# A change to a kernel

A Trainium2 kernel in Tile for eight cores. Each change is traced through the code before it is run; then its result is given, and at the end why.

## The inputs

From the reference program:

~~~python
D_MODEL = 1024
BATCH = 1
SEQ = 256
DEPTH = 1
DEC_BATCH = 1
DEC_SEQ = 512
PAST_LEN = 128
HEAD_DIM = 64
N_Q_HEADS = 8
N_KV_HEADS = 2
GQA_GROUP = N_Q_HEADS // N_KV_HEADS
ATTN_WIDTH = N_Q_HEADS * HEAD_DIM
KV_WIDTH = N_KV_HEADS * HEAD_DIM
WINDOW = 128
BLOCK = 128
ROPE_DIM = HEAD_DIM // 4
ROPE_THETA = 500000.0
HYENA_WIDTH = D_MODEL // 2
HYENA_ORDER = 2
SHORT_CONV = 3
FILTER_EMB = 33
FILTER_HIDDEN = 64
N_DIRS = 2
FILTER_OUT = N_DIRS * HYENA_ORDER * HYENA_WIDTH
DECAY_PCT_SHORT = 0.3
DECAY_PCT_LONG = 1.5
DECAY_TARGET = 1e-2
DECAY_SHIFT = 0.05
D_FF = 4 * D_MODEL
NORM_EPS = 1e-6
Q_END = ATTN_WIDTH
K_END = Q_END + KV_WIDTH
V_END = K_END + KV_WIDTH
HY_END = V_END + (HYENA_ORDER + 1) * HYENA_WIDTH
IN_PROJ_WIDTH = HY_END + 2 * D_MODEL
NEG_INF = -1e30
kernel_name = 'hybrid_swa_hyena_adaln_encoder'
~~~

The reference program's inputs, by name, type and shape, before any split over the cores:

~~~text
x_prompt: bfloat16 [1, 256, 1024]
x_sample: bfloat16 [1, 512, 1024]
c_prompt: bfloat16 [1, 1024]
c_sample: bfloat16 [1, 1024]
w_ada: bfloat16 [1, 1024, 6144]
b_ada: bfloat16 [1, 6144]
norm1_g: bfloat16 [1, 1024]
w_in: bfloat16 [1, 1024, 4352]
attn_sink: bfloat16 [1, 8]
conv_w: bfloat16 [1, 3, 1536]
conv_b: bfloat16 [1, 1536]
filt_w1: bfloat16 [1, 33, 64]
filt_b1: bfloat16 [1, 64]
filt_freq1: bfloat16 [1, 64]
filt_w2: bfloat16 [1, 64, 64]
filt_b2: bfloat16 [1, 64]
filt_freq2: bfloat16 [1, 64]
filt_w3: bfloat16 [1, 64, 2048]
hyena_bias: bfloat16 [1, 2, 512]
w_attn_o: bfloat16 [1, 512, 1024]
w_hyena_o: bfloat16 [1, 512, 1024]
w_out: bfloat16 [1, 1024, 1024]
norm2_g: bfloat16 [1, 1024]
w_up: bfloat16 [1, 1024, 4096]
w_down: bfloat16 [1, 4096, 1024]
w_ada_final: bfloat16 [1024, 2048]
b_ada_final: bfloat16 [2048]
final_g: bfloat16 [1024]
~~~

## The kernel

This version passes the check below. Parts that the changes do not touch are left out, as marked.

~~~python
import math
from contextlib import ExitStack
import numpy as np
import ml_dtypes
from concourse import mybir, bass
from concourse.libnrt import PhysicalAddress, get_dma_mask_from_physical, logical_to_physical_core_id
FP = mybir.dt.float32
BF = mybir.dt.bfloat16
ACT = mybir.ActivationFunctionType
ALU = mybir.AluOpType
AX = mybir.AxisListType
ALLC = ("core_a", "core_b", "hbm")
G = [list(range(8))]
EPS = 1e-6
def bc(ap, dim, n):
    shp = list(ap.shape)
    shp[dim] = n
    return ap.broadcast_to(shp)
def input_shard_spec():
    return {
        "c_sample": (None, ALLC),
        "c_prompt": (None, ALLC),
        "w_ada": (None, ALLC, None),
        "w_ada_final": (ALLC, None),
        "w_up": (None, None, ALLC),
        "w_down": (None, ALLC, None),
    }
# ... lines 28 to 34 left out
    def part(a):
        return np.ascontiguousarray(a.reshape(4, 128, -1).transpose(1, 0, 2))
    fwd = np.stack([part(c[perm]), part(s[perm])], axis=1)
    inv = np.stack([part(c.T), part(s.T)], axis=1)
    def zfeat(L):
        tt = np.linspace(0.0, 1.0, L, dtype=np.float32)[:, None]
        w = (2.0 * math.pi * np.arange(L, dtype=np.float32)[:, None] / L).astype(np.float32)
        fr = np.linspace(1e-4, 15, 16, dtype=np.float32)[None, :]
        return np.concatenate([tt, np.cos(fr * w), -np.sin(fr * w)], axis=-1), tt
# ... lines 44 to 58 left out
    ident = np.eye(128, dtype=np.float32)
    qi = np.arange(128)[:, None]
    kj = np.arange(128)[None, :]
    mprev = np.where(kj >= qi, 0.0, -1e30)
    mnext = np.where(kj <= qi, 0.0, -1e30)
# ... lines 64 to 70 left out
def kernel(tc, ins, outs):
    nc = tc.nc
    T = _tables()
# ... lines 74 to 79 left out
    V, A, P, PE, S = nc.vector, nc.scalar, nc.gpsimd, nc.tensor, nc.sync
    SEQ = ((0, 0, 512), (1, 512, 256))
    def after(inst, other):
        tc.add_manual_dep(inst.ins, other.ins.name, mybir.DependencyInfo(mybir.DependencyClass.Sync, mybir.DependencyReason.DATA))
    ET = mybir.EngineType
    with ExitStack() as top, ExitStack() as stack:
# ... lines 86 to 91 left out
        pa_ = stack.enter_context(tc.psum_pool(name="pat", bufs=3))
        def st(shape, dt, name):
            return sb.tile(shape, dt, name=name)
        def s1(shape, dt, name):
            return pool1.tile(shape, dt, name=name)
        cT = st([128, 2], BF, "cT")
        wada = pool1.tile([128, 2048], BF, name="wada", tag="wa")
        xw = pool1.tile([128, 6, 1024], BF, name="xw", tag="xw")
        xin = [xw[:, i] for i in range(6)]
        misc = st([128, 512], BF, "misc")
        ident, mprev, mnext, swap = (misc[:, 128 * i:128 * i + 128] for i in range(4))
# ... lines 103 to 117 left out
        wG = s1([128, 8, 256], BF, "wG")
# ... lines 119 to 123 left out
        def xload(i, E):
            src = ins["x_sample"][0][128 * i:128 * i + 128] if i < 4 else ins["x_prompt"][0][128 * (i - 4):128 * (i - 3)]
            return E.dma_start(out=xin[i], in_=src)
# ... lines 127 to 139 left out
        P.dma_start(out=vrow[0:48, :], in_=ins["b_ada"].rearrange("o (g p) -> (o g) p", p=128))
        P.dma_start(out=vrow[48:56, :], in_=ins["norm1_g"].rearrange("o (g p) -> (o g) p", p=128))
# ... lines 142 to 144 left out
        HY = 768
# ... lines 146 to 187 left out
        warm = st([128, 1], FP, "warm")
        A.activation(warm[:], epst[:], ACT.Silu)
        m1a = st([128, 8, 32], FP, "m1a")
        m2a = s1([128, 8, 96], FP, "m2a")
        GT = st([128, 8, 2, 96], BF, "GT")
        AH = st([128, 8, 96], BF, "AH")
        cc = stack.enter_context(tc.collective(replica_groups=G, shared_outs=[m1a[:], m2a[:], GT[:], AH[:]], sems=5))
        sems = list(cc.sems)
        def send(cc, sem, dst, src, **kw):
            inc = cc.remote_dma_broadcast_einops(dst, src, remote_sem=sem, **kw)
            cc.wait_inc(sem, inc, acquire=[dst])
        AG = dict(repeat="R p f -> S p R f")
        A2A = dict(rearrange="R p S c -> S p R c")
        cs = st([128, 2], BF, "cs")
        def mods_send(w, n, al, sem, E):
            ps = pt.tile([128, n, 2], FP, name="mp", tag="t")
            for j in range(n):
                PE.matmul(ps[:, j], w[:, 128 * j:128 * j + 128], cs[:], start=True, stop=True)
            mine = st([128, 2 * n], FP, al.name + "m")
            cp = (V.tensor_copy if E is V else A.copy)(mine[:], ps[:].rearrange("p n c -> p (n c)"))
            send(cc, sem, al[:], mine[:], **AG)
            return cp
        def mods_sum(n, al):
            res = st([128, n, 2], FP, al.name + "s")
            V.tensor_reduce(res[:].rearrange("p n c -> p (n c)"), al[:].rearrange("p r f -> p f r"), AX.X, ALU.add)
            return res
        def bc2(ap):
            return bc(ap.unsqueeze(2), 2, 2)
# ... lines 216 to 219 left out
        def square(i, E, sl=slice(0, 1024), acc=None):
            sqj = wk.tile([128, 1024], BF, name="sqj", tag="sqj", bufs=2)
            acc = ssq[i] if acc is None else acc
            if E is V:
                V.scalar_tensor_tensor(sqj[:, sl], xin[i][:, sl], 1.0, xin[i][:, sl], ALU.mult, ALU.mult, accum_out=acc[:])
            else:
                A.activation(sqj[:, sl], xin[i][:, sl], ACT.Square, accum_out=acc[:])
        def scale_a(i):
            V.tensor_scalar(ssq[i][:], ssq[i][:], 1.0 / 1024, EPS, ALU.mult, ALU.add)
            P.tensor_tensor(rs1[i][:], ssq[i][:], mhalf[:], ALU.pow)
        def scale_b(i):
            V.tensor_scalar(xin[i], xin[i], rs1[i][:], None, ALU.mult)
        def flip(i):
            for k in range(8):
                o = xp[k // 2][:, k % 2, 128 * i:128 * i + 128] if i < 4 else xp[4 + k // 4][:, k % 4, 128 * (i - 4):128 * (i - 3)]
                PE.transpose(o, xin[i][:, 128 * k:128 * k + 128], ident)
        h = s1([128, 8, 768], BF, "h")
        def modulate(sq, k, E):
            t0, n = SEQ[sq][1:]
            src = xp[k // 2][:, k % 2, :] if sq == 0 else xp[4 + k // 4][:, k % 4, :]
            if E is V:
                V.tensor_scalar(h[:, k, t0:t0 + n], src, a1[:, k, sq:sq + 1], m1[:, k, sq:sq + 1], ALU.mult, ALU.add)
            else:
                A.activation(h[:, k, t0:t0 + n], src, ACT.Identity, scale=a1[:, k, sq:sq + 1], bias=m1[:, k, sq:sq + 1])
        MAGIC = 12582912.0
        HV = (slice(0, 384), slice(384, 768))
        fu = s1([64, 768], FP, "fu")
        fr = s1([64, 768], FP, "fr")
        def fpre(pairs):
            res = []
            for sl in HV:
                ps = pa_.tile([64, 384], FP, name="fp", tag="a")
                for i, (lhs, rhs) in enumerate(pairs):
                    PE.matmul(ps[:], lhs, rhs[:, sl], start=(i == 0), stop=(i == len(pairs) - 1))
                res.append(ps)
            return res
        def farg(ps, bi):
            for sl, p in zip(HV, ps):
                A.activation(fu[:, sl], p[:], ACT.Identity, scale=fs[:, bi + 1:bi + 2], bias=fb[:, bi:bi + 1])
        def fred(hv=HV, E=V):
            for sl in hv:
                E.tensor_scalar(fr[:, sl], fu[:, sl], MAGIC, MAGIC, ALU.add, ALU.subtract)
                E.tensor_tensor(fu[:, sl], fu[:, sl], fr[:, sl], ALU.subtract)
        def fsin(o, hv=HV):
            for sl in hv:
                A.activation(o[:, sl], fu[:, sl], ACT.Sin, scale=2 * math.pi * (1 - 2e-7))
        def proj(w, sq, order=range(8), late=False):
            t0, n = SEQ[sq][1:]
            ps = (pa_ if late else pt).tile([128, 512], FP, name="pj", tag="a" if late else "t")
            for i, k in enumerate(order):
                PE.matmul(ps[:, 0:n], w[:, k], h[:, k, t0:t0 + n], start=(i == 0), stop=(i == 7))
            return ps[:, 0:n]
        A.activation(cs[:], cT[:], ACT.Silu)
        square(0, A)
# ... lines 274 to 277 left out
        hot = pt.tile([128, 512], FP, name="hot", tag="t")
        for b in range(4):
            xp[b] = (px if b < 3 else pa_).tile([128, 2, 512], BF, name="xpa", tag="x" if b < 3 else "a")
        for _ in range(6):
            PE.matmul(hot[:], ident, misc[:], start=True, stop=True)
        scale_b(0)
        scale_a(2)
        scale_b(1)
        cp = mods_send(wada, 16, m1a, sems[0], V)
        after(gated, cp)
        flip(0)
        flip(1)
# ... lines 290 to 300 left out
        V.tensor_tensor(ssq[3][:], ssq[3][:], ssqh[:], ALU.add)
        scale_a(3)
        farg(f1, 0)
        vp = pt.tile([128, 56], BF, name="vp", tag="t")
        PE.transpose(vp[:], vrow[0:56, :], ident[0:56, 0:56])
        vec = st([128, 88], FP, "vec")
        scale_b(3)
        V.tensor_copy(vec[:, 0:56], vp[:])
        flip(3)
        h1 = s1([64, 768], FP, "fh1")
        fred(HV[:1], P)
        m1 = mods_sum(16, m1a)
        V.tensor_tensor(m1[:], m1[:], bc2(vec[:, 0:16]), ALU.add)
        a1 = st([128, 8, 2], FP, "a1")
        V.scalar_tensor_tensor(a1[:], m1[:, 8:16], 1.0, bc2(vec[:, 48:56]), ALU.add, ALU.mult)
        h1h = s1([64, 768], BF, "h1h")
        h1l = s1([64, 768], BF, "h1l")
        KO = (2, 0, 3, 1, 4, 5, 6, 7)
        for k in KO:
            modulate(0, k, A if k in (0, 1, 6) else V)
        pA0 = proj(wA, 0, KO)
        cvp = pa_.tile([128, 8], BF, name="cvp", tag="a")
        PE.transpose(cvp[0:64, 0:4], cvr[:, 0, :], ident[0:4, 0:4])
        PE.transpose(cvp[64:128, 0:4], cvr[:, 2, :], ident[0:4, 0:4])
        PE.transpose(cvp[:, 4:8], cvr[:, 0:2, :].rearrange("t g c -> t (g c)"), ident[0:4, 0:4])
        pC0 = proj(wC, 0)
        square(5, A)
        fred(HV[1:], V)
# ... lines 329 to 347 left out
        for b in range(2):
            xp[4 + b] = px.tile([128, 4, 256], BF, name="xpb", tag="x")
# ... lines 350 to 352 left out
        for i in range(3):
            V.tensor_scalar(dg[:, i], ident, cv[:, i:i + 1], None, ALU.mult)
        fred()
        h2f = s1([64, 768], BF, "fh2")
        KP = (0, 4, 1, 5, 2, 6, 3, 7)
        for k in KP:
            modulate(1, k, V if k > 3 else A)
        fsin(h2f)
        pB0 = proj(wB, 0)
        uB = s1([128, 768], BF, "uB")
        A.copy(uB[:, 0:512], pB0)
        A.activation(warm[0:64], h2f[:, 0:1], ACT.Exp)
        ah = st([128, 8, 96], BF, "ah")
        cC = s1([128, 770], BF, "cC")
        pr = slice(64, 128)
        def conv_c(a, n):
            d = cC[pr, a:a + n]
            A.activation(d, uC[pr, a + 1:a + 1 + n], ACT.Identity, scale=cv[pr, 5:6], bias=cv[pr, 7:8])
            V.scalar_tensor_tensor(d, uC[pr, a:a + n], cv[pr, 4:5], d, ALU.mult, ALU.add)
            V.scalar_tensor_tensor(d, uC[pr, a + 2:a + 2 + n], cv[pr, 6:7], d, ALU.mult, ALU.add)
        taps = pool1.tile([128, 6, 256], BF, name="taps", tag="wa")
        def tap(j2):
            ps = pa_.tile([128, 2, 256], FP, name="tp", tag="a")
            for jj in range(2):
                j = 2 * j2 + jj
                PE.matmul(ps[:, jj], h2f[:, 128 * j:128 * j + 128], w3pm[:].rearrange("h a b -> h (a b)"), start=True, stop=True)
            V.tensor_tensor(taps[:, 2 * j2:2 * j2 + 2].rearrange("p j (g c) -> p j g c", c=64),
                            ps[:].rearrange("p j (g c) -> p j g c", c=64),
                            bc(dec[:, 2 * j2:2 * j2 + 2].unsqueeze(2), 2, 4), ALU.mult)
        xv = s1([128, 6, 128], BF, "xv")
        def conv_mm(js):
            xvp = px.tile([128, 4, 128], FP, name="xvp", tag="x")
            a, b_ = js[0], js[-1] + 1
            for j in js:
                for i in range(3):
                    b = 256 * (j % 2) + j // 2 + i if j < 4 else 514 + 128 * (j - 4) + i
                    src = uA[:, b:b + 256 - j // 2:2] if j < 4 else uA[:, b:b + 128]
                    PE.matmul(xvp[:, j - a], src, dg[:, i], start=(i == 0), stop=(i == 2))
            V.tensor_tensor(xv[:, a:b_].rearrange("p j (g c) -> p j g c", g=2), xvp[:, 0:b_ - a].rearrange("p j (g c) -> p j g c", g=2),
                            bc(cbr[:, 0:3:2, :].unsqueeze(1), 1, b_ - a), ALU.add)
        hb = [wk.tile([128, 128], FP, name="hb", tag="hb") for _ in range(2)]
# ... lines 394 to 409 left out
        O = [st([96, 7, 512], BF, f"O{i}") for i in range(2)]
        for o in O:
            P.memset(o[:], 0.0)
        wad2 = pool1.tile([128, 6144], BF, name="wad2", tag="xw")
        S.dma_start(out=wad2[:, 0:2048], in_=ins["w_ada"][0][:, 2048:4096])
        S.dma_start(out=wad2[:, 2048:4096], in_=ins["w_ada"][0][:, 4096:6144])
        S.dma_start(out=wad2[:, 4096:6144], in_=ins["w_ada_final"][:, :])
        S.dma_start(out=wo[0:64], in_=ins["w_attn_o"][0].rearrange("(r p) n -> p r n", p=64))
        S.dma_start(out=wo[64:128], in_=ins["w_hyena_o"][0].rearrange("(r p) n -> p r n", p=64))
        S.dma_start(out=x96[0:64, :], in_=ins["x_sample"][0][bass.ds(pid * 64, 64), :])
        S.dma_start(out=x96[64:96, :], in_=ins["x_prompt"][0][bass.ds(pid * 32, 32), :])
        wout_l = []
        for i in range(2):
            wout_l.append(S.dma_start(out=wout[:, 4 * i:4 * i + 4], in_=ins["w_out"][0][512 * i:512 * i + 512].rearrange("(k p) n -> p k n", p=128)))
        spec = s1([128, 2, 6, 128], BF, "spec")
        def spectra(s0, nj, nk, j0, k0, N):
            for cs_ in (1, 0):
                ps = px.tile([128, 512], FP, name="sp", tag="x")
                for kc in range(nk):
                    for j in range(nj):
                        PE.matmul(ps[:, 128 * kc:128 * kc + 128], fwdT[:, cs_, j, 128 * kc:128 * kc + 128],
                                  taps[:, j0 + j, 128 * cs_:128 * cs_ + 128], start=(j == 0), stop=(j == nj - 1))
                src = ps[:, 0:128 * nk].rearrange("p (k c) -> p k c", c=128)
                if cs_:
                    A.activation(spec[:, 1, k0:k0 + nk], src, ACT.Copy, scale=2.0 / N)
                else:
                    V.scalar_tensor_tensor(spec[:, 0, k0:k0 + nk], src, 2.0 / N, bc(hb[s0][:].unsqueeze(1), 1, nk), ALU.mult, ALU.add)
        def forward(rhs):
            U = []
            for c_ in range(2):
                u = px.tile([128, 6, 64], FP, name="U", tag="x")
                for kc in range(6):
                    nj, j0, kk = (4, 0, kc) if kc < 4 else (2, 4, kc - 4)
                    for j in range(nj):
                        PE.matmul(u[:, kc], fwdT[:, c_, j, 128 * kk:128 * kk + 128], rhs(j0 + j),
                                  start=(j == 0), stop=(j == nj - 1))
                U.append(u)
            return U
        def multiply(U, o):
            t1 = wk.tile([128, 2, 6, 64], BF, name="t1", tag="t1")
            t2 = wk.tile([128, 2, 6, 64], BF, name="t2", tag="t2")
            Y = wk.tile([128, 2, 6, 64], BF, name="Y", tag="Y")
            for c_ in range(2):
                V.tensor_tensor(t1[:, c_], U[c_][:], spec[:, 0, :, 64 * o:64 * o + 64], ALU.mult)
                V.tensor_tensor(t2[:, c_], U[c_][:], spec[:, 1, :, 64 * o:64 * o + 64], ALU.mult)
            V.tensor_tensor(Y[:, 0], t1[:, 0], t2[:, 1], ALU.subtract)
            V.tensor_tensor(Y[:, 1], t1[:, 1], t2[:, 0], ALU.add)
            return Y
        qT = s1([64, 768], BF, "qT")
        kT = s1([64, 768], BF, "kT")
        swt = s1([128, 768], BF, "swt")
        def swap_mm(sq):
            t0, n = SEQ[sq][1:]
            sw = pt.tile([128, 512], FP, name="sw", tag="t")
            PE.matmul(sw[:, 0:n], swap, uB[:, t0:t0 + n], start=True, stop=True)
            return sw[:, 0:n]
        def rotate(sq, sw):
            t0, n = SEQ[sq][1:]
            sl = slice(t0, t0 + n)
            V.tensor_tensor(swt[:, sl], sw, rope[:, 1, sl], ALU.mult)
            V.tensor_tensor(uB[:, sl], uB[:, sl], rope[:, 0, sl], ALU.mult)
            V.tensor_tensor(qT[:, sl], uB[0:64, sl], swt[0:64, sl], ALU.add)
            V.tensor_tensor(kT[:, sl], uB[64:128, sl], swt[64:128, sl], ALU.add)
        att = {}
        def blocks_of(i):
            lo, hi = (0, 4) if i < 4 else (4, 6)
            return [b for b in (i - 1, i, i + 1) if lo <= b < hi]
        def att_a(i):
            bl = blocks_of(i)
            w = 128 * len(bl)
            sc = pa_.tile([128, 512], FP, name="sc", tag="a")
            for bi, b in enumerate(bl):
                o = sc[:, 128 * bi:128 * bi + 128]
                PE.matmul(o, qT[:, 128 * i:128 * i + 128], kT[:, 128 * b:128 * b + 128], start=True, stop=(b == i))
                if b != i:
                    PE.matmul(o, ident, mprev if b < i else mnext, start=False, stop=True)
            mx = wk.tile([128, 1], FP, name="mx", tag="mx", bufs=4)
            V.tensor_reduce(mx[:], sc[:, 0:w], AX.X, ALU.max)
            nm = wk.tile([128, 1], FP, name="nm", tag="nm", bufs=4)
            V.tensor_scalar(nm[:], mx[:], -0.125, nsink[:], ALU.mult, ALU.min)
            e = wk.tile([128, 384], BF, name="e", tag="e", bufs=4)
            esum = wk.tile([128, 1], FP, name="esum", tag="esum", bufs=4)
            A.activation(e[:, 0:w], sc[:, 0:w], ACT.Exp, bias=nm[:], scale=0.125, accum_out=esum[:])
            es = wk.tile([128, 1], FP, name="es", tag="es", bufs=4)
            A.activation(es[:], nm[:], ACT.Exp, bias=sink_f[:])
            att[i] = (sc, e, es, esum, bl, w)
        def att_b(i):
            sc, e, es, esum, bl, w = att[i]
            V.tensor_tensor(es[:], es[:], esum[:], ALU.add)
            V.reciprocal(es[:], es[:])
            V.tensor_scalar(e[:, 0:w], e[:, 0:w], es[:], None, ALU.mult)
        def att_c(i):
            sc, e, es, esum, bl, w = att[i]
            ep = sc[:].bitcast(BF)[:, 0:384]
            for bi in range(len(bl)):
                PE.transpose(ep[:, 128 * bi:128 * bi + 128], e[:, 128 * bi:128 * bi + 128], ident)
            eT = wk.tile([128, 384], BF, name="eT", tag="eT", bufs=4)
            A.copy(eT[:, 0:w], ep[:, 0:w])
            att[i] += (eT,)
        def att_d(i):
            sc, e, es, esum, bl, w, eT = att[i]
            oc = sc[0:64, 384:512]
            for bi, b in enumerate(bl):
                PE.matmul(oc, vT[:, b], eT[:, 128 * bi:128 * bi + 128], start=(bi == 0), stop=(bi == len(bl) - 1))
            if i < 4:
                A.copy(ah[0:64, 2 * i:2 * i + 2, 0:64], oc.rearrange("p (s c) -> p s c", c=64))
            else:
                A.copy(ah[0:64, 4 * (i - 4):4 * (i - 3), 64:96], oc.rearrange("p (s c) -> p s c", c=32))
        gt = [wk.tile([128, 8, 96], BF, name="g", tag="g") for _ in range(2)]
        def gate(q, sq):
            ps = proj(wG[:, :, 128 * q:128 * q + 128], sq, late=q == 1)
            CSq = (slice(0, 64), slice(64, 96))[sq]
            A.activation(gt[q][:, :, CSq], ps.rearrange("p (s c) -> p s c", s=8), ACT.Tanh, scale=0.5)
        def gate_send(q):
            ts = V.tensor_scalar(gt[q][:], gt[q][:], 0.5, 0.5, ALU.mult, ALU.add)
            send(cc, sems[3 + q], GT[:, :, q], gt[q][:], **A2A)
            return ts
        vT = s1([128, 6, 64], BF, "vT")
        def flip_v(js):
            vtp = pt.tile([128, 4, 64], BF, name="vtp", tag="t")
            for i, j in enumerate(js):
                b = 1 + 128 * j if j < 4 else 515 + 128 * (j - 4)
                PE.transpose(vtp[:, i], uC[0:64, b:b + 128], ident[0:64, 0:64])
            A.copy(vT[:, js[0]:js[-1] + 1], vtp[:, 0:len(js)])
        sw0 = swap_mm(0)
        rotate(0, sw0)
# ... lines 536 to 542 left out
        spectra(1, 2, 2, 4, 4, 512)
        vp2 = pt.tile([128, 32], BF, name="vp2", tag="t")
        PE.transpose(vp2[:], vrow2[:], ident[0:32, 0:32])
        U0 = forward(lambda j: xv[:, j, 64:128])
        Y0 = multiply(U0, 0)
        V.tensor_copy(vec[:, 56:88], vp2[:])
        att_a(0)
        att_a(1)
        att_a(2)
        yp = px.tile([128, 6, 64], FP, name="yp", tag="x")
        for j in range(6):
            cols = slice(256 * (j % 2) + (j // 2 if j < 4 else 0), 256 * (j % 2) + 256, 2)
            ks = [(c_, kc) for kc in range(4 if j < 4 else 2) for c_ in range(2)]
            for i, (c_, kc) in enumerate(ks):
                PE.matmul(yp[:, j], invT[:, c_, kc, cols], Y0[:, c_, kc if j < 4 else kc + 4], start=(i == 0), stop=(i == len(ks) - 1))
        z1 = s1([128, 6, 64], BF, "z1")
        V.tensor_tensor(z1[:], yp[:], xv[:, :, 0:64], ALU.mult)
        gate(0, 1)
        att_b(0)
        att_b(1)
        att_b(2)
        U1 = forward(lambda j: z1[:, j])
        Y1 = multiply(U1, 1)
        att_c(0)
        att_c(1)
        att_c(2)
        att_d(0)
        att_d(1)
        att_d(2)
        att_a(3)
        att_a(4)
        att_a(5)
        cp2 = mods_send(wad2, 48, m2a, sems[1], A)
        after(wout_l[1], cp2)
        zp = [px.tile([128, 512], FP, name="zp", tag="x") for _ in range(2)]
        for i in range(8):
            PE.matmul(zp[0][64:128, :], Y1[:, i % 2, i // 2], invT[:, i % 2, i // 2, :], start=(i == 0), stop=(i == 7))
        for i in range(4):
            PE.matmul(zp[1][64:128, 0:256], Y1[:, i % 2, 4 + i // 2], invT[:, i % 2, i // 2, 0:512:2], start=(i == 0), stop=(i == 3))
        att_b(3)
# ... lines 583 to 586 left out
        att_c(5)
        V.tensor_tensor(ah[64:128, :, 0:64], zp[0][64:128, :].rearrange("p (s c) -> p s c", c=64),
                        cC[64:128, 0:512].rearrange("p (s c) -> p s c", c=64), ALU.mult)
        V.tensor_tensor(ah[64:128, :, 64:96], zp[1][64:128, 0:256].rearrange("p (s c) -> p s c", c=32),
                        cC[64:128, 514:770].rearrange("p (s c) -> p s c", c=32), ALU.mult)
        gate(0, 0)
        att_d(3)
        att_d(4)
        att_d(5)
        send(cc, sems[2], AH[:], ah[:], **A2A)
        gate_send(0)
        xrp = pa_.tile([128, 8, 96], BF, name="xrp", tag="a")
        for k in range(8):
            PE.transpose(xrp[:, k], x96[:, 128 * k:128 * k + 128], ident[0:96, 0:96])
        gate(1, 0)
        m2 = mods_sum(48, m2a)
        V.tensor_tensor(m2[:, 0:32], m2[:, 0:32], bc2(vec[:, 16:48]), ALU.add)
        V.tensor_tensor(m2[:, 32:48], m2[:, 32:48], bc2(vec[:, 72:88]), ALU.add)
        for o, gcol in ((16, 56), (40, 64)):
            V.tensor_scalar(m2[:, o:o + 8], m2[:, o:o + 8], 1.0, None, ALU.add)
            V.tensor_tensor(m2[:, o:o + 8], m2[:, o:o + 8], bc2(vec[:, gcol:gcol + 8]), ALU.mult)
        m2b = st([128, 48, 2], BF, "m2b")
        V.tensor_copy(m2b[:], m2[:])
        mga = st([128, 8, 2], FP, "mga")
        V.tensor_tensor(mga[:], m2[:, 0:8], m2[:, 16:24], ALU.mult)
        mk = st([2, 4], FP, "mk")
        V.tensor_scalar(mk[:, 0:2], ident[0:2, 0:2], 1.0 / 1024, None, ALU.mult)
        V.tensor_scalar(mk[:, 2:4], ident[0:2, 0:2], EPS, None, ALU.mult)
        def table(src, name):
            t = st([128, 8, 96], FP, name)
            A.copy(t[:, :, 0:64], bc(src[:, :, 0:1], 2, 64))
            A.copy(t[:, :, 64:96], bc(src[:, :, 1:2], 2, 32))
            return t
        xT = st([128, 8, 96], FP, "xT")
        V.tensor_copy(xT[:], xrp[:])
        tA2 = table(m2[:, 16:24], "tA2")
        gate(1, 1)
        gl = gate_send(1)
        A.activation(warm[0:64], gt[1][0:64, 0, 95:96], ACT.Sqrt)
        tGA = table(mga, "tGA")
        XA = st([128, 8, 96], FP, "XA")
        V.tensor_tensor(XA[:], xT[:], tA2[:], ALU.mult)
        brow = st([2, 512], BF, "brow")
        shrow = st([2, 1024], BF, "shrow")
        bcol = st([128, 4, 2], BF, "bcol")
        stack.close()
        pool3 = stack.enter_context(tc.sbuf_pool(name="ph3", bufs=1, reuse_waits="tile"))
        p4 = stack.enter_context(tc.psum_pool(name="p4", bufs=4))
        p2 = stack.enter_context(tc.psum_pool(name="p2", bufs=2))
        pq = stack.enter_context(tc.psum_pool(name="pq", bufs=2))
        def s3(shape, dt, name):
            return pool3.tile(shape, dt, name=name)
        wup = s3([128, 8, 512], BF, "wup")
        wup_l = S.dma_start(out=wup[:], in_=ins["w_up"][0].rearrange("(k p) n -> p k n", p=128))
        after(wup_l, gl)
        wdn = s3([128, 4, 1024], BF, "wdn")
        wdn_l = S.dma_start(out=wdn[:], in_=ins["w_down"][0].rearrange("(k p) n -> p k n", p=128))
        H2 = [s3([128, 8, n, 96], BF, f"H2{i}") for i, n in enumerate((1, 1, 2, 2, 2))]
        HK = ((0, 0), (1, 0), (2, 0), (2, 1), (3, 0), (3, 1), (4, 0), (4, 1))
        stdA = s3([2, 8, 96], BF, "stdA")
        Ds = [s3([128, 8, 2, 64], BF, f"Ds{i}") for i in range(4)]
        Dp = [s3([128, 8, 4, 32], BF, f"Dp{i}") for i in range(2)]
        shared = H2 + [stdA] + Ds + Dp + O
        cc = stack.enter_context(tc.collective(replica_groups=G, shared_outs=[t[:] for t in shared], sems=16))
        sems = list(cc.sems)
        def rows(dst, cols):
            rp = pq.tile([2, 512], FP, name="rp", tag="q")
            for m in range(4):
                PE.matmul(rp[:, 128 * m:128 * m + 128], cols(m), ident, start=True, stop=True)
            A.copy(dst, rp[:])
        GTv = GT[:].rearrange("p r q c -> p (r q) c")
        mgb = []
        for hf in range(2):
            pa = p4.tile([128, 4, 96], FP, name="pa", tag="s")
            ph = p4.tile([128, 4, 96], FP, name="ph", tag="s")
            for mm in range(4):
                m = 4 * hf + mm
                for r in range(8):
                    for ps, p0 in ((pa, 0), (ph, 64)):
                        PE.matmul(ps[:, mm], wo[p0:p0 + 64, r, 128 * m:128 * m + 128], AH[p0:p0 + 64, r], start=(r == 0), stop=(r == 7))
            mg = s3([128, 4, 96], BF, f"mg{hf}")
            mg2 = s3([128, 4, 96], BF, f"mh{hf}")
            mb = s3([128, 4, 96], BF, f"mb{hf}")
            V.tensor_tensor(mg[:], pa[:], GTv[:, 4 * hf:4 * hf + 4], ALU.mult)
            V.tensor_tensor(mg2[:], ph[:], GTv[:, 8 + 4 * hf:12 + 4 * hf], ALU.mult)
            V.tensor_tensor(mb[:], mg[:], mg2[:], ALU.add)
            mgb.append(mb)
        tG1 = table(m2[:, 0:8], "tG1")
        tG2 = table(m2[:, 24:32], "tG2")
        tAF = table(m2[:, 40:48], "tAF")
        for hf in range(2):
            rows(shrow[:, 512 * hf:512 * hf + 512], lambda m: m2b[:, 32 + 4 * hf + m])
        po = [p2.tile([128, 2, 96], FP, name="po", tag="p") for _ in range(2)]
        po += [p4.tile([128, 2, 96], FP, name="po", tag="s") for _ in range(2)]
        for m in range(8):
            for k in range(4):
                PE.matmul(po[m // 2][:, m % 2], wout[:, k, 128 * m:128 * m + 128], mgb[0][:, k], start=(k == 0 and m % 2 == 0), stop=False)
        x2 = s3([128, 8, 96], FP, "x2")
        pos = s3([128, 8, 96], FP, "pos")
        for c in range(4):
            for m in (2 * c, 2 * c + 1):
                for k in range(4, 8):
                    PE.matmul(po[c][:, m % 2], wout[:, k, 128 * m:128 * m + 128], mgb[1][:, k - 4], start=False, stop=(k == 7 and m % 2 == 1))
            sl = slice(2 * c, 2 * c + 2)
            ga = wk.tile([128, 2, 96], FP, name="ga", tag="ga")
            V.tensor_tensor(ga[:], po[c][:], tGA[:, sl], ALU.mult)
            A.copy(pos[:, sl], po[c][:])
            xa = s3([128, 2, 96], BF, f"xa{c}")
            if c == 0:
                for i in range(2):
                    V.tensor_tensor(xa[:, i], ga[:, i], XA[:, i], ALU.add)
                    send(cc, sems[i], H2[i][:, :, 0], xa[:, i], **AG)
            else:
                last = V.tensor_tensor(xa[:], ga[:], XA[:, sl], ALU.add)
                send(cc, sems[c + 1], H2[c + 1][:].rearrange("p r k c -> p r (k c)"), xa[:].rearrange("p k c -> p (k c)"), **AG)
        bps = pq.tile([128, 4, 2], FP, name="bps", tag="q")
        for m in range(4):
            for k in range(8):
                PE.matmul(bps[:, m], wup[:, k, 128 * m:128 * m + 128], m2b[:, 8 + k], start=(k == 0), stop=(k == 7))
        V.tensor_copy(bcol[:], bps[:])
        after(wdn_l, last)
        sq2 = s3([128, 8, 96], BF, "sq2")
        for sl in (slice(0, 4), slice(4, 8)):
            V.tensor_tensor(x2[:, sl], pos[:, sl], tG1[:, sl], ALU.mult)
            V.tensor_tensor(x2[:, sl], x2[:, sl], xT[:, sl], ALU.add)
            A.activation(sq2[:, sl], x2[:, sl], ACT.Square)
        us = [p4.tile([128, 512], FP, name="us", tag="s") for _ in range(4)]
        up = [p2.tile([128, 2, 256], FP, name="upp", tag="p") for _ in range(2)]
        def up_mm(k, m, sq):
            h_, o = HK[k]
            w = wup[:, k, 128 * m:128 * m + 128]
            if sq == 0:
                PE.matmul(us[m][:], w, H2[h_][:, :, o, 0:64], start=(k == 0), stop=False)
            else:
                PE.matmul(up[m // 2][:, m % 2], w, H2[h_][:, :, o, 64:96], start=(k == 0 and m % 2 == 0), stop=False)
        def up_step(k):
            for m in range(4):
                for sq in range(2):
                    up_mm(k, m, sq)
        for k in range(2):
            up_step(k)
        ss = pq.tile([128, 96], FP, name="ss", tag="q")
        for k in range(8):
            PE.matmul(ss[:], ones[:], sq2[:, k], start=(k == 0), stop=(k == 7))
        CS = (slice(0, 64), slice(64, 96))
        std = s3([2, 96], BF, "std")
        for sq in range(2):
            A.activation(std[:, CS[sq]], ss[0:2, CS[sq]], ACT.Sqrt, scale=mk[:, sq:sq + 1], bias=mk[:, 2 + sq:3 + sq])
        send(cc, sems[5], stdA[:], std[:], **AG)
        r2 = s3([128, 96], FP, "r2")
        V.tensor_scalar(r2[:], ss[:], 1.0 / 1024, EPS, ALU.mult, ALU.add)
        V.reciprocal(r2[:], r2[:])
        V.tensor_tensor(tG2[:], tG2[:], bc(r2[:].unsqueeze(1), 1, 8), ALU.mult)
        for k in range(2, 4):
            up_step(k)
        rows(brow[:], lambda m: bcol[:, m])
        for k in range(4, 7):
            up_step(k)
        act = s3([128, 4, 768], BF, "act")
        ra = [s3([128, 512], BF, f"ra{m}") for m in range(6)]
        for m in range(4):
            up_mm(7, m, 0)
            PE.matmul(us[m][:], brow[:, 128 * m:128 * m + 128], stdA[:, :, CS[0]], start=False, stop=True)
            A.activation(ra[m][:], us[m][:], ACT.Relu)
            V.tensor_tensor(act[:, m, 0:512], ra[m][:], ra[m][:], ALU.mult)
        for m in range(4):
            up_mm(7, m, 1)
        for j in range(2):
            for m in (2 * j, 2 * j + 1):
                PE.matmul(up[j][:, m % 2], brow[:, 128 * m:128 * m + 128], stdA[:, :, CS[1]], start=False, stop=(m % 2 == 1))
            A.activation(ra[4 + j][:].rearrange("p (a c) -> p a c", a=2), up[j][:], ACT.Relu)
            r_ = ra[4 + j][:].rearrange("p (a c) -> p a c", a=2)
            V.tensor_tensor(act[:, 2 * j:2 * j + 2, 512:768], r_, r_, ALU.mult)
        x3 = s3([128, 8, 96], FP, "x3")
        xf = s3([128, 8, 96], BF, "xf")
        NT = (64, 32)
        def down(sq, c, D, sem, nm):
            t0, n, nt = SEQ[sq][1], SEQ[sq][2], NT[sq]
            dm = pool3.tile([128, 8, nm, nt], BF, name=f"dm{sq}{c}", tag="dm", bufs=4)
            for mm in range(nm):
                m = nm * c + mm
                if sq == 0:
                    ps = p4.tile([128, 512], FP, name="dn", tag="s")
                else:
                    ps = p2.tile([128, 256], FP, name="dnp", tag="p")
                for k in (0, 1, 2, 3):
                    PE.matmul(ps[:], wdn[:, k, 128 * m:128 * m + 128], act[:, k, t0:t0 + n], start=(k == 0), stop=(k == 3))
                A.copy(dm[:, :, mm], ps[:].rearrange("p (s c) -> p s c", c=nt))
            send(cc, sem, D[:].rearrange("p r m c -> p r (m c)"), dm[:].rearrange("p s m c -> p s (m c)"), **A2A)
        sq3 = {}
        def total(sq, c, D, nm):
            nt, cs_ = NT[sq], CS[sq]
            sl = slice(nm * c, nm * c + nm)
            s = s3([128, nm, nt], FP, f"s{sq}{c}")
            if sq == 0:
                V.tensor_reduce(s[:], D[:].rearrange("p r m c -> p m c r"), AX.X, ALU.add)
                src = s[:]
            else:
                sp = p2.tile([128, nm, nt], FP, name="sp", tag="p")
                for r in range(8):
                    PE.matmul(sp[:], ident, D[:, r], start=(r == 0), stop=(r == 7))
                src = sp[:]
            V.tensor_tensor(s[:], src, tG2[:, sl, cs_], ALU.mult)
            V.tensor_tensor(x3[:, sl, cs_], s[:], x2[:, sl, cs_], ALU.add)
            q = s3([128, nm, nt], BF, f"q{sq}{c}")
            V.tensor_tensor(q[:], x3[:, sl, cs_], x3[:, sl, cs_], ALU.mult)
            (V if (sq, c) == (1, 1) else P).tensor_tensor(xf[:, sl, cs_], x3[:, sl, cs_], tAF[:, sl, cs_], ALU.mult)
            for mm in range(nm):
                sq3[sq, nm * c + mm] = q[:, mm]
        def sums(sq, ms):
            for m in ms:
                PE.matmul(fss[sq], sq3[sq, m], ones[:, 0:1], start=(m == 0), stop=(m == 7))
                PE.matmul(fst[sq], ones[:, 0:NT[sq]], sq3[sq, m], start=(m == 0), stop=(m == 7))
        yo = s3([96, 1024], BF, "yo")
        r3 = s3([96, 1], FP, "r3")
        def to_first(sem, dst, src):
            for arm in tc.SwitchCoreId([ET.Pool], n=256):
                rank = arm.logical % 8
                phys = [logical_to_physical_core_id(arm.logical - rank + r, arm.node_id_4) for r in range(8)]
                masks = [get_dma_mask_from_physical(p, phys[0]) for p in phys]
                pa = PhysicalAddress.from_phys(phys[0])
                for i in range(2):
                    cols = slice(512 * i, 512 * i + 512)
                    if rank:
                        cc.remote_dma(dst[i][:, rank - 1], src[:, cols], remote_sem=sem[i], pid=pa.pnc, routing_id=pa.rid, dma_engine_mask=masks[rank])
                    else:
                        cc.wait_inc(sem[i], sum(bin(m).count("1") for m in masks[1:]), acquire=[dst[i]])
        yts = {}
        def turn(sq, ms):
            pr, cs_ = CS[sq], CS[sq]
            for m in ms:
                if m % 4 == 0:
                    yts[sq, m // 4] = p4.tile([96, 512], FP, name="yt", tag="s")
                yt = yts[sq, m // 4]
                PE.matmul(yt[pr, 128 * (m % 4):128 * (m % 4) + 128], xf[:, m, cs_], ident, start=(m % 4 == 0), stop=False)
        srs = {}
        def roots(sq):
            nt, pr = NT[sq], CS[sq]
            srs[sq] = s3([2, nt], BF, f"sr{sq}")
            A.activation(r3[pr], fss[sq], ACT.Sqrt, scale=1.0 / 1024, bias=epst[pr])
            A.activation(srs[sq][:], fst[sq][0:2], ACT.Sqrt, scale=mk[:, sq:sq + 1], bias=mk[:, 2 + sq:3 + sq])
            V.reciprocal(r3[pr], r3[pr])
        def finish(sq, sem, out):
            nt, cs_ = NT[sq], CS[sq]
            pr = CS[sq]
            sr = srs[sq]
            for hf in range(2):
                PE.matmul(yts[sq, hf][pr], sr[:], shrow[:, 512 * hf:512 * hf + 512], start=False, stop=True)
            A.activation(yo[pr, 0:512], yts[sq, 0][pr], ACT.Copy, scale=r3[pr])
            V.tensor_scalar(yo[pr, 512:1024], yts[sq, 1][pr], r3[pr], None, ALU.mult)
            ov = out[0].rearrange("(r j) n -> j r n", j=nt)
            S.dma_start(out=out[0][0:nt], in_=yo[pr])
            to_first(sem, [O[i][pr] for i in range(2)], yo[pr])
            for i in range(2):
                S.dma_start(out=ov[:, 1:8, 512 * i:512 * i + 512], in_=O[i][pr])
        fs_ = [pq.tile([128, 512], FP, name="fss", tag="q") for _ in range(2)]
        fss = [fs_[0][0:64, 0:1], fs_[1][64:96, 0:1]]
        fst = [fs_[1][0:64, 64:128], None]
        fst[1] = None
        for c in range(4):
            down(0, c, Ds[c], sems[6 + c], 2)
        total(0, 0, Ds[0], 2)
        down(1, 0, Dp[0], sems[10], 4)
        total(0, 1, Ds[1], 2)
        down(1, 1, Dp[1], sems[11], 4)
        sums(0, range(4))
        turn(0, range(4))
        total(0, 2, Ds[2], 2)
        sums(0, range(4, 6))
        turn(0, range(4, 6))
        total(0, 3, Ds[3], 2)
        total(1, 0, Dp[0], 4)
        sums(0, range(6, 8))
        turn(0, range(6, 8))
        fst[1] = p2.tile([32, 512], FP, name="fst1", tag="p")[:, 0:32]
        roots(0)
        sums(1, range(4))
        turn(1, range(4))
        total(1, 1, Dp[1], 4)
        finish(0, sems[12:14], outs[1])
        sums(1, range(4, 8))
        roots(1)
        turn(1, range(4, 8))
        finish(1, sems[14:16], outs[0])
~~~

## The check

Each version is built for the chip and then run in the instruction-level simulator with its race detector on. The run must end, and the outputs must be finite and agree with the reference within bounds. A version can fail by a data race, a semaphore race, a deadlock, NaN or inf, wrong values, a read of memory that it has not written, or a refusal by the build. The simulator fills memory that was never written with NaN and refuses most reads of bytes that still belong to an earlier tile. Tile gives a tile its slot at its first write; tiles of one tag take their slots in the order in which the code first writes them, while other ready work may be reordered; a deadlock over slots is found when the kernel is built.

## Change 1, to the kernel above

~~~diff
--- before.py
+++ after.py
@@ -304,12 +304,12 @@
         vp = pt.tile([128, 56], BF, name="vp", tag="t")
         PE.transpose(vp[:], vrow[0:56, :], ident[0:56, 0:56])
         vec = st([128, 88], FP, "vec")
+        m1 = mods_sum(16, m1a)
         scale_b(3)
         V.tensor_copy(vec[:, 0:56], vp[:])
         flip(3)
         h1 = s1([64, 768], FP, "fh1")
         fred(HV[:1], P)
-        m1 = mods_sum(16, m1a)
         V.tensor_tensor(m1[:], m1[:], bc2(vec[:, 0:16]), ALU.add)
         a1 = st([128, 8, 2], FP, "a1")
         V.scalar_tensor_tensor(a1[:], m1[:, 8:16], 1.0, bc2(vec[:, 48:56]), ALU.add, ALU.mult)
@@ -474,15 +474,22 @@
         def blocks_of(i):
             lo, hi = (0, 4) if i < 4 else (4, 6)
             return [b for b in (i - 1, i, i + 1) if lo <= b < hi]
+        def att_m(i):
+            bl = blocks_of(i)
+            sc = pa_.tile([128, 512], FP, name="sc", tag="a")
+            first = True
+            for bi, b in enumerate(bl):
+                if b != i:
+                    PE.matmul(sc[:, 128 * bi:128 * bi + 128], ident, mprev if b < i else mnext, start=first, stop=False)
+                    first = False
+            att[i] = sc
         def att_a(i):
             bl = blocks_of(i)
             w = 128 * len(bl)
-            sc = pa_.tile([128, 512], FP, name="sc", tag="a")
+            sc = att[i]
             for bi, b in enumerate(bl):
-                o = sc[:, 128 * bi:128 * bi + 128]
-                PE.matmul(o, qT[:, 128 * i:128 * i + 128], kT[:, 128 * b:128 * b + 128], start=True, stop=(b == i))
-                if b != i:
-                    PE.matmul(o, ident, mprev if b < i else mnext, start=False, stop=True)
+                PE.matmul(sc[:, 128 * bi:128 * bi + 128], qT[:, 128 * i:128 * i + 128], kT[:, 128 * b:128 * b + 128],
+                          start=False, stop=(bi == len(bl) - 1))
             mx = wk.tile([128, 1], FP, name="mx", tag="mx", bufs=4)
             V.tensor_reduce(mx[:], sc[:, 0:w], AX.X, ALU.max)
             nm = wk.tile([128, 1], FP, name="nm", tag="nm", bufs=4)
@@ -546,9 +553,10 @@
         U0 = forward(lambda j: xv[:, j, 64:128])
         Y0 = multiply(U0, 0)
         V.tensor_copy(vec[:, 56:88], vp2[:])
-        att_a(0)
-        att_a(1)
-        att_a(2)
+        for i in range(3):
+            att_m(i)
+        for i in range(3):
+            att_a(i)
         yp = px.tile([128, 6, 64], FP, name="yp", tag="x")
         for j in range(6):
             cols = slice(256 * (j % 2) + (j // 2 if j < 4 else 0), 256 * (j % 2) + 256, 2)
@@ -569,11 +577,10 @@
         att_d(0)
         att_d(1)
         att_d(2)
-        att_a(3)
-        att_a(4)
-        att_a(5)
-        cp2 = mods_send(wad2, 48, m2a, sems[1], A)
-        after(wout_l[1], cp2)
+        for i in range(3, 6):
+            att_m(i)
+        for i in range(3, 6):
+            att_a(i)
         zp = [px.tile([128, 512], FP, name="zp", tag="x") for _ in range(2)]
         for i in range(8):
             PE.matmul(zp[0][64:128, :], Y1[:, i % 2, i // 2], invT[:, i % 2, i // 2, :], start=(i == 0), stop=(i == 7))
@@ -590,15 +597,21 @@
         V.tensor_tensor(ah[64:128, :, 64:96], zp[1][64:128, 0:256].rearrange("p (s c) -> p s c", c=32),
                         cC[64:128, 514:770].rearrange("p (s c) -> p s c", c=32), ALU.mult)
         gate(0, 0)
+        gate(1, 1)
         att_d(3)
         att_d(4)
         att_d(5)
         send(cc, sems[2], AH[:], ah[:], **A2A)
         gate_send(0)
+        cp2 = mods_send(wad2, 48, m2a, sems[1], A)
         xrp = pa_.tile([128, 8, 96], BF, name="xrp", tag="a")
         for k in range(8):
             PE.transpose(xrp[:, k], x96[:, 128 * k:128 * k + 128], ident[0:96, 0:96])
+        xT = st([128, 8, 96], FP, "xT")
         gate(1, 0)
+        V.tensor_copy(xT[:], xrp[:])
+        gl = gate_send(1)
+        A.activation(warm[0:64], gt[1][0:64, 0, 95:96], ACT.Sqrt)
         m2 = mods_sum(48, m2a)
         V.tensor_tensor(m2[:, 0:32], m2[:, 0:32], bc2(vec[:, 16:48]), ALU.add)
         V.tensor_tensor(m2[:, 32:48], m2[:, 32:48], bc2(vec[:, 72:88]), ALU.add)
@@ -617,15 +630,8 @@
             A.copy(t[:, :, 0:64], bc(src[:, :, 0:1], 2, 64))
             A.copy(t[:, :, 64:96], bc(src[:, :, 1:2], 2, 32))
             return t
-        xT = st([128, 8, 96], FP, "xT")
-        V.tensor_copy(xT[:], xrp[:])
         tA2 = table(m2[:, 16:24], "tA2")
-        gate(1, 1)
-        gl = gate_send(1)
-        A.activation(warm[0:64], gt[1][0:64, 0, 95:96], ACT.Sqrt)
         tGA = table(mga, "tGA")
-        XA = st([128, 8, 96], FP, "XA")
-        V.tensor_tensor(XA[:], xT[:], tA2[:], ALU.mult)
         brow = st([2, 512], BF, "brow")
         shrow = st([2, 1024], BF, "shrow")
         bcol = st([128, 4, 2], BF, "bcol")
@@ -671,11 +677,9 @@
             V.tensor_tensor(mg2[:], ph[:], GTv[:, 8 + 4 * hf:12 + 4 * hf], ALU.mult)
             V.tensor_tensor(mb[:], mg[:], mg2[:], ALU.add)
             mgb.append(mb)
+        XA = st([128, 8, 96], FP, "XA")
+        V.tensor_tensor(XA[:], xT[:], tA2[:], ALU.mult)
         tG1 = table(m2[:, 0:8], "tG1")
-        tG2 = table(m2[:, 24:32], "tG2")
-        tAF = table(m2[:, 40:48], "tAF")
-        for hf in range(2):
-            rows(shrow[:, 512 * hf:512 * hf + 512], lambda m: m2b[:, 32 + 4 * hf + m])
         po = [p2.tile([128, 2, 96], FP, name="po", tag="p") for _ in range(2)]
         po += [p4.tile([128, 2, 96], FP, name="po", tag="s") for _ in range(2)]
         for m in range(8):
@@ -699,6 +703,8 @@
             else:
                 last = V.tensor_tensor(xa[:], ga[:], XA[:, sl], ALU.add)
                 send(cc, sems[c + 1], H2[c + 1][:].rearrange("p r k c -> p r (k c)"), xa[:].rearrange("p k c -> p (k c)"), **AG)
+        for hf in range(2):
+            rows(shrow[:, 512 * hf:512 * hf + 512], lambda m: m2b[:, 32 + 4 * hf + m])
         bps = pq.tile([128, 4, 2], FP, name="bps", tag="q")
         for m in range(4):
             for k in range(8):
@@ -710,15 +716,17 @@
             V.tensor_tensor(x2[:, sl], pos[:, sl], tG1[:, sl], ALU.mult)
             V.tensor_tensor(x2[:, sl], x2[:, sl], xT[:, sl], ALU.add)
             A.activation(sq2[:, sl], x2[:, sl], ACT.Square)
+        tG2 = table(m2[:, 24:32], "tG2")
+        tAF = table(m2[:, 40:48], "tAF")
         us = [p4.tile([128, 512], FP, name="us", tag="s") for _ in range(4)]
         up = [p2.tile([128, 2, 256], FP, name="upp", tag="p") for _ in range(2)]
-        def up_mm(k, m, sq):
+        def up_mm(k, m, sq, stop=False):
             h_, o = HK[k]
             w = wup[:, k, 128 * m:128 * m + 128]
             if sq == 0:
-                PE.matmul(us[m][:], w, H2[h_][:, :, o, 0:64], start=(k == 0), stop=False)
+                PE.matmul(us[m][:], w, H2[h_][:, :, o, 0:64], start=(k == 0), stop=stop)
             else:
-                PE.matmul(up[m // 2][:, m % 2], w, H2[h_][:, :, o, 64:96], start=(k == 0 and m % 2 == 0), stop=False)
+                PE.matmul(up[m // 2][:, m % 2], w, H2[h_][:, :, o, 64:96], start=(k == 0 and m % 2 == 0), stop=stop)
         def up_step(k):
             for m in range(4):
                 for sq in range(2):
@@ -740,20 +748,22 @@
         for k in range(2, 4):
             up_step(k)
         rows(brow[:], lambda m: bcol[:, m])
-        for k in range(4, 7):
+        for k in range(4, 6):
             up_step(k)
+        for sq in range(2):
+            for m in range(4):
+                o = us[m][:] if sq == 0 else up[m // 2][:, m % 2]
+                PE.matmul(o, brow[:, 128 * m:128 * m + 128], stdA[:, :, CS[sq]], start=False, stop=False)
+        up_step(6)
         act = s3([128, 4, 768], BF, "act")
         ra = [s3([128, 512], BF, f"ra{m}") for m in range(6)]
         for m in range(4):
-            up_mm(7, m, 0)
-            PE.matmul(us[m][:], brow[:, 128 * m:128 * m + 128], stdA[:, :, CS[0]], start=False, stop=True)
+            up_mm(7, m, 0, True)
             A.activation(ra[m][:], us[m][:], ACT.Relu)
             V.tensor_tensor(act[:, m, 0:512], ra[m][:], ra[m][:], ALU.mult)
         for m in range(4):
-            up_mm(7, m, 1)
+            up_mm(7, m, 1, m % 2 == 1)
         for j in range(2):
-            for m in (2 * j, 2 * j + 1):
-                PE.matmul(up[j][:, m % 2], brow[:, 128 * m:128 * m + 128], stdA[:, :, CS[1]], start=False, stop=(m % 2 == 1))
             A.activation(ra[4 + j][:].rearrange("p (a c) -> p a c", a=2), up[j][:], ACT.Relu)
             r_ = ra[4 + j][:].rearrange("p (a c) -> p a c", a=2)
             V.tensor_tensor(act[:, 2 * j:2 * j + 2, 512:768], r_, r_, ALU.mult)
@@ -790,7 +800,7 @@
             V.tensor_tensor(x3[:, sl, cs_], s[:], x2[:, sl, cs_], ALU.add)
             q = s3([128, nm, nt], BF, f"q{sq}{c}")
             V.tensor_tensor(q[:], x3[:, sl, cs_], x3[:, sl, cs_], ALU.mult)
-            (V if (sq, c) == (1, 1) else P).tensor_tensor(xf[:, sl, cs_], x3[:, sl, cs_], tAF[:, sl, cs_], ALU.mult)
+            (P if (sq, c) in ((0, 0), (0, 1), (0, 2)) else V).tensor_tensor(xf[:, sl, cs_], x3[:, sl, cs_], tAF[:, sl, cs_], ALU.mult)
             for mm in range(nm):
                 sq3[sq, nm * c + mm] = q[:, mm]
         def sums(sq, ms):
@@ -849,22 +859,18 @@
         down(1, 0, Dp[0], sems[10], 4)
         total(0, 1, Ds[1], 2)
         down(1, 1, Dp[1], sems[11], 4)
-        sums(0, range(4))
+        total(0, 2, Ds[2], 2)
+        sums(0, range(6))
         turn(0, range(4))
-        total(0, 2, Ds[2], 2)
-        sums(0, range(4, 6))
-        turn(0, range(4, 6))
         total(0, 3, Ds[3], 2)
+        sums(0, range(6, 8))
+        turn(0, range(4, 8))
+        roots(0)
+        finish(0, sems[12:14], outs[1])
+        fst[1] = p2.tile([32, 512], FP, name="fst1", tag="p")[:, 0:32]
         total(1, 0, Dp[0], 4)
-        sums(0, range(6, 8))
-        turn(0, range(6, 8))
-        fst[1] = p2.tile([32, 512], FP, name="fst1", tag="p")[:, 0:32]
-        roots(0)
-        sums(1, range(4))
-        turn(1, range(4))
         total(1, 1, Dp[1], 4)
-        finish(0, sems[12:14], outs[1])
-        sums(1, range(4, 8))
+        sums(1, range(8))
         roots(1)
-        turn(1, range(4, 8))
+        turn(1, range(8))
         finish(1, sems[14:16], outs[0])
~~~

### Trace

1. Hunks in order.
   - `m1 = mods_sum(16, m1a)` moves above `scale_b(3)`.
   - New `att_m` writes the masks into `sc` (pool `pat`, tag "a"); `att_a` now only adds scores with `start=False`.
   - The calls for 0..2 and 3..5 become mask loops and then score loops. `mods_send(wad2, ...)` leaves that place and `after(wout_l[1], cp2)` goes.
   - `gate(1, 1)` moves before `att_d(3)`; `mods_send` follows `gate_send(0)`; `xT`, `gl` and `warm` move up.
   - `XA` moves past `stack.close()`; `tG2`, `tAF` and the `shrow` rows move later.
   - The bias matmuls on `us`/`up` move before `up_step(6)`; stops go on k=7.
   - `xf` engine choice changes; the tail is reordered with `finish(0)` before `total(1, ...)`.

2. `mods_sum(16, m1a)` earlier: could Vector wait on a remote send that itself needs later Vector work? The send's `mine` copy is made by `mods_send(wada, 16, m1a, sems[0], V)`, earlier, with no input from `scale_b(3)` or `vec`. Every core sends before it sums. The bias add still follows the copy of `vec[:, 0:56]`. No cycle.

3. Accumulation bits in `sc`. The tile is 512 fp32 columns, 2048 bytes, one bank. The Trainium skill on PSUM states that a first matmul clears bits over the whole bank on the quadrants written, and that a later one overwrites where clear and adds where set.
   - i=0: `blocks_of` gives [0, 1]. The mask goes to columns 128:256 with start true. Score 0 on 0:128 finds clear bits and overwrites; score 1 adds to the mask.
   - i=1: [0, 1, 2]. Mask at 0:128 starts, mask at 256:384 overwrites with start false. Scores: add, overwrite, add.
   - i=3: [2, 3]; mask at 0:128 starts, score 1 overwrites. i=4: [4, 5]; i=5: [4, 5].
   Every i has at least one neighbour, so a start is always issued. All outputs cover 128 partitions, so all four quadrants are cleared. The sum is the same score plus 0 or -1e30.

4. Could a diagonal score run before the starting mask, as they use different columns? For i=0 the mask reads only `ident` and `mnext`, loaded long before, while the score needs `qT` and `kT`. The mask comes first in code, and two TensorE writes into one bank of one tile keep that order in the queue under Tile, so the score cannot run ahead of it. TensorE matmuls complete in issue order. The order holds.

5. Names: `att[i] = sc` in `att_m`, read in `att_a`, then replaced by the tuple that `att_b` to `att_d` unpack. `att_m(3)` comes after `att_d(0)`, so slots 0..2 of tag "a" have their last readers earlier in code. That closes.

6. `gate(1, 1)` calls `proj(..., late=True)`, taking tag "a" with `bufs=3`. At that point sc3, sc4 and sc5 hold all three slots, and their last accesses are in `att_d(3..5)`, written afterwards. Is that a slot deadlock? The first matmul of `pj` must wait for a release. `att_d(3)` writes `sc[0:64, 384:512]`, an already placed tile, from `vT` and `eT`, and its `A.copy` goes to `ah`. None of these needs `pj` or a new "a" tile, nor `gt[1]`. They are ready work that may be scheduled ahead of the blocked gate. After `att_d(3)` sc3 is released and `pj` takes its slot; then `xrp` and `gate(1, 0)` take the next ones in code order. The only tag whose order is fixed is "a", and no earlier "a" tile depends on `pj`. So there is no cycle, provided blocked work is passed by; this is the riskiest spot.

7. Gate data: `gt[1]` columns 64:96 are written by `gate(1, 1)`, 0:64 by `gate(1, 0)`, both before `gate_send(1)`. `gt[0]` has `gate(0, 1)` and `gate(0, 0)` before `gate_send(0)`. `warm` takes Sqrt of 0.5·tanh+0.5, not negative. `gl` exists before `after(wup_l, gl)`.

8. Send order becomes sems 2, 3, 1, 4 on all cores alike. Each send's source (`ah`, `gt`, `mine`) is local and needs no value received in this group, so waits cannot close a ring. The semaphores stay one per transfer. The removed `after(wout_l[1], cp2)` ordered a load of `wout` only; `wout` itself is a tile whose readers Tile tracks, and `cp2` reads `wad2` results in PSUM, not `wout`.

9. `XA` after the close: its operands `xT` and `tA2` come from `st`, the same `sb` pool that already served `tG1` after the close. `XA` is written before the `ga` loop reads it. `tG2` is written before `V.tensor_tensor(tG2...)` with `r2`; `tAF` before `total`; `shrow` before `finish`. Tag "q" sees rp, rp, bps, ss, rp, fss twice, each early one copied out in turn: two slots suffice.

10. Up projection. `us[m]` is started at k=0, and the bias matmul of 512 columns (8×64) adds between k=5 and k=6 with start false. `brow` is written by `rows` before it, and `stdA` is received from sends that depend on `ss`, not on `us`. The last write `up_mm(7, m, 0, True)` precedes the Relu. For `up[0]`, m=0 then m=1 with stop on the second, as the bank held one start at k=0, m=0; the same for m=2, 3. The set of addends is unchanged.

11. Tail. `sums(0, range(6))` needs q from `total(0, 0..2)`, m=0..5: present. `sums(0, 6..7)` and `turn(0, 4..7)` follow `total(0, 3)`. `roots(0)` uses `fss[0]` and `fst[0]`, complete then. `fst[1]` is assigned before `sums(1, range(8))`. Tag "p": two `sp` tiles, each released after its Vector read, then fst1. Tag "s": four `yt`, in order. `xf` on Vector or Pool has SBUF operands only.

12. `finish(0)` blocks Pool on rank 0 until the other cores send `yo`. Do those cores need anything from rank 0 issued later? Their `yo[0:64]` needs `Ds` only, whose sends, and those of `Dp`, are all earlier in code. `total(1, 0)` and `total(1, 1)` now use Vector for `xf`, so they do not sit behind the Pool wait. The `finish(1)` transfer follows in the same order on every core. No cycle. Rows 64:96 of `yo`, `r3` and `O` are disjoint from rows 0:64. `fs_[1]` is shared by `fst[0]` in quadrants 0–1 and `fss[1]` in quadrant 2, so a start in one leaves the other's bits.

13. Weighing: the mask-first accumulation, the moved readers and the reordered tail all close. The riskiest new access is the `pj` tile of `gate(1, 1)`, closed by `att_d(3)` using only placed tiles and `A.copy(ah...)` freeing sc3. Forecast: the version passes, with a build deadlock as the main residual risk.

Verdict before the run: it passes the check (chance of passing: 77 in 100).

### Result

The version deadlocked.

~~~text
concourse.bass_interp.DeadlockException: Deadlock detected!
Tile pj_947 (needed by I-948, InstMatmult from kernel.py::270) is waiting for a slot of tag 'a' of pool 'pat' (bufs=3); all of that tag's slots are held by sc_861, sc_863, sc_865.
If the tiles on a line above must be live at the same time, raise bufs= for their tag or give some of them another tag.
Core 0, ins I-949, InstMatmult from kernel.py::270 deadlocked waiting for instruction I-948, InstMatmult from kernel.py::270 to start in instruction I-949
Core 0, ins I-950, InstMatmult from kernel.py::270 deadlocked waiting for instruction I-949, InstMatmult from kernel.py::270 to start in instruction I-950
Core 0, ins I-956, InstActivation from kernel.py::529 deadlocked waiting for instruction I-955, InstMatmult from kernel.py::270 to complete in instruction I-956
Core 0, ins I-957, InstMatmult from kernel.py::520 deadlocked waiting for instruction I-955, InstMatmult from kernel.py::270 to start in instruction I-957
Core 0, ins I-958, InstMatmult from kernel.py::520 deadlocked waiting for instruction I-957, InstMatmult from kernels/tile
~~~

## Trying a fix

The message says that `pj_947`, first written by I-948 (line 270, in `proj`), waits for a slot of tag 'a', whose three slots `sc_861`, `sc_863` and `sc_865` hold. The change put `gate(1, 1)` before `att_d(3)`; with `late=True` it takes that tag while the tiles of `att_a(3)` to `att_a(5)` still have readers to come. I-948 to I-955 are its eight matmuls and I-956 its Tanh. I-957 (line 520), the first matmul of `att_d(3)`, waits for I-955 to start, so the release stands behind the request in TensorE's order. Step 6 let blocked work be passed by; it was not. The request has to follow those readers, so `gate(1, 1)` goes directly after `att_d(5)`, still ahead of `gate_send(1)`. Of the other moved requests, `att_m(3)` to `att_m(5)` already follow `att_d(0)` to `att_d(2)`.

~~~diff
--- before.py
+++ after.py
@@ -598,8 +598,8 @@
                         cC[64:128, 514:770].rearrange("p (s c) -> p s c", c=32), ALU.mult)
         gate(0, 0)
-        gate(1, 1)
         att_d(3)
         att_d(4)
         att_d(5)
+        gate(1, 1)
         send(cc, sems[2], AH[:], ah[:], **A2A)
         gate_send(0)
~~~

Every last reader of the three `sc` tiles now precedes the new `pj` in code. The following requests of tag 'a' are that `pj`, `xrp` and the `pj` of `gate(1, 0)`: three tiles for three slots, none waiting for a later reader. No storage is added. The main risk is a second fault that the deadlock hid, in the mask-first accumulation or the reordered tail; both recount as sound, so a pass is likely. Chance of passing: 83 in 100.

The patched version passed the check.

The run confirms that placing `gate(1, 1)` after `att_d(5)` cures the fault for the check; the patched version was not run on a chip. The patch gives up the gate's place ahead of `att_d(3)`. "The request has to follow those readers" asks too much: one free slot is enough, so by the count directly after `att_d(3)` would also do, which no run tested.

## Why change 1 failed

The deciding rule comes from the message and from the kernel's `tc.manual_schedule`, which lists `ET.PE`: the later TensorE matmul is not taken past the blocked one, even when its own operands are ready and its tile is placed.

Before the change `gate(1, 1)` followed `att_d(5)`, `xrp` and `gate(1, 0)`. All three `sc` tiles had then had their last reads in earlier code, which protected the same `late=q == 1` line.

On a chip. The build stops while the instructions are being ordered, so no program exists and nothing reaches a chip.

The trace in hindsight. Step 6 found the exact cycle and closed it wrongly: "They are ready work that may be scheduled ahead of the blocked gate." It asked only whether the operands of `att_d(3)` were ready and whether its tile was placed. Its own proviso, "provided blocked work is passed by", was left open. Step 4 meanwhile relied on the code order of two matmuls. Step 6 is also wrong that "The only tag whose order is fixed is "a"": the tiles of every tag are first written in code order. Step 13 repeats the false closure when it calls the `pj` tile "closed by `att_d(3)`".

The printed code shows the held slots: `bufs=3`, three live `sc` tiles, `late=q == 1`, and `oc` cut from `sc` in calls after the gate. The patched version changes nothing but that order.

Step 12 is also wrong that `finish(0)` blocks Pool on rank 0. `cc.wait_inc(sem[i], ..., acquire=[dst[i]])` executes nothing by default. Later accesses to those buffers, here the stores from `O[i][pr]`, wait for the count. Moving `xf` to Vector therefore avoids no such wait. The step's "needs `Ds` only" is too narrow as well: `yo[0:64]` also rests on `x2`, `tG2`, `tAF` and `shrow`, and so on the received `AH`, `GT` and `m2a`. Their sends are all earlier in code too, so this closes no ring.

The words of step 8, "needs no value received in this group", hold only among the four sends it lists. `ah` and `gt` are computed from `h`, which `modulate` scales with `a1` and shifts with `m1`, and these come from `m1a`, received on `sems[0]` of the same collective. That closes no ring, because the send on `sems[0]` needs nothing received.

To carry over. When a change moves a matmul that first writes a new PSUM tile ahead of the last users of that tag's tiles, count the live slots. If all are held and the releasing chain contains a later matmul, do not assume that matmul will be scheduled past the blocked one.
